# A change to a kernel

A Trainium2 kernel in raw Bass. Each change is traced through the code before it is run; then its result is given, and at the end why.

## The inputs

From the reference program:

~~~python
D_MODEL = 1024
BATCH = 1
SEQ = 2048
DEPTH = 2
N_MIXERS = 2
N_ATTN_LAYERS = (DEPTH + 1) // 2
N_REC_LAYERS = DEPTH // 2
HEAD_DIM = 64
N_HEADS = D_MODEL // HEAD_DIM
N_KV_HEADS = 2
GROUP = N_HEADS // N_KV_HEADS
ATTN_WIDTH = N_HEADS * HEAD_DIM
KV_WIDTH = N_KV_HEADS * HEAD_DIM
ATTN_IN = 2 * ATTN_WIDTH + 2 * KV_WIDTH
WINDOW = 128
ATTN_BLOCK = 128
ROPE_THETA = 500000.0
ROPE_DIM = HEAD_DIM // 4
REC_HEADS = 8
REC_KEY_DIM = 128
REC_VALUE_DIM = D_MODEL // REC_HEADS
FORGET_DIM = REC_HEADS * REC_KEY_DIM
REC_WIDTH = REC_HEADS * REC_VALUE_DIM
REC_IN = 2 * FORGET_DIM + 2 * REC_WIDTH
REC_CHUNK = 32
NORM_EPS = 1e-6
DEPTH_2 = 1
D_MIX = D_MODEL
GLA_HEADS = 4
GLA_DK = 64
GLA_DV = 128
GLA_KW = GLA_HEADS * GLA_DK
GLA_VW = GLA_HEADS * GLA_DV
GLA_GATE_RANK = 16
GLA_TAU = 16.0
GLA_CHUNK = 64
RWKV_HEAD = 64
RWKV_W = D_MIX - GLA_VW
RWKV_HEADS = RWKV_W // RWKV_HEAD
RWKV_DECAY_RANK = 64
RWKV_A_RANK = 64
RWKV_GN_EPS = 64e-5
GLA_IN = sum(GLA_SPLITS)
def setup_inputs(seed=0):
    out = dict(first_inputs(seed))
    for name, value in second_inputs(seed + 1).items():
        if name != "x":
            out[name + "_2"] = value
    return out
def setup_inputs(seed=0):
    import zlib
    import numpy as np
    out = dict(_drawn_inputs(seed))
    spreads = {}
    factors = {'attn_sinks': 5.612,
     'rec_gnorm_w': 3.957,
     'gla_gate_bias_2': 4.971,
     'gla_norm_w_2': 4.459,
     'rwkv_w_up_2': 4.257,
     'rwkv_a0_2': 6.77,
     'rwkv_k_k_2': 4.081,
     'rwkv_k_a_2': 3.382,
     'rwkv_ln_w_2': 4.76,
     'rwkv_ln_b_2': 22.312}
    for name, (base, spread) in spreads.items():
        noise = np.random.default_rng([zlib.crc32(name.encode()), seed]).standard_normal(out[name].shape)
        drawn = base * np.exp(spread * noise) if base else spread * noise
        out[name] = __import__('jax').numpy.asarray(drawn.astype(out[name].dtype))
    for name, factor in factors.items():
        out[name] = (out[name] * factor).astype(out[name].dtype)
    return out
~~~

## The kernel

This version passes the check below. Parts that the changes do not touch are left out, as marked.

~~~python
import itertools
from contextlib import ExitStack
import numpy as np
import concourse.bass as bass
from concourse import mybir
F32 = mybir.dt.float32
F32R = mybir.dt.float32r
I32 = mybir.dt.int32
I8 = mybir.dt.int8
ACT = mybir.ActivationFunctionType
ALU = mybir.AluOpType
AX = mybir.AxisListType
P = 128
T = 2048
D = 1024
NT = T // P
KC = D // P
G = 512
NG = T // G
# ... lines 20 to 50 left out
for _name, (_, _, _n) in VECTORS.items():
# ... lines 52 to 101 left out
class Steps:
    def __init__(self, sem, names, each):
        self.sem, self.names, self.each, self.n, self.base = sem, names, each, 0, 0
    def did(self, name):
        assert self.names[(self.n - self.base) % len(self.names)] == name, (name, self.names)
        self.n += 1
        return self.sem, self.each
    def by(self, name, unit=0):
        assert unit >= 0, (name, unit)
        return self.sem, self.each * (self.base + unit * len(self.names) + self.names.index(name) + 1)
    def end(self):
        return self.sem, self.each * self.n
class Banks:
    def __init__(self, aps):
        self.aps, self.order, self.place = aps, [], {}
    def take(self, *what):
        i = len(self.order)
        self.order.append(what)
        self.place[what] = self.aps[i % len(self.aps)]
        before = self.order[i - len(self.aps)] if i >= len(self.aps) else None
        return self.place[what], before
# ... lines 123 to 132 left out
    for _ in gen:
# ... lines 134 to 150 left out
class Core:
    def __init__(self, nc, ctx, ins, spans, at):
        self.nc, self.ctx, self.ins, self.table = nc, ctx, ins, None
        self.pe, self.act, self.dve, self.pool, self.sp = nc.tensor, nc.scalar, nc.vector, nc.gpsimd, nc.sync
        self.every, self.stores, self.known = [], [], {}
        self.before, self.freed, self.ready, self.moved, self.last_store, self.banks_free, self.head, self.fin = [], [], [], [], None, [], None, None
        self.bank = [ctx.enter_context(nc.psum_tensor(f"bank{i}", [P, 512], F32))[:, :] for i in range(8)]
# ... lines 158 to 160 left out
        self.hT, self.hT_cut = whole("hT"), self.second_name("hT_cut", KC * T, at_byte, KC)
        at_byte = nc.sbuf_base
        self.oT, self.oT_cut = whole("oT"), self.second_name("oT_cut", KC * T, at_byte, KC)
# ... lines 164 to 170 left out
        self.arena = sb("arena", self.arena_words)
# ... lines 172 to 206 left out
        self.before = [s.end() for s in self.every if s.n and s not in kept]
        self.every, self.used, self.table = list(kept), 0, None
    def settle(self, *engines):
        for e in engines:
            for s in self.before:
                e.wait_ge(*s)
# ... lines 213 to 236 left out
    b, before = banks.take(f"h{half}", tile)
# ... lines 238 to 241 left out
        ins = pe.transpose(b[:, j * P:(j + 1) * P], h[:, c * P:(c + 1) * P], k.c("ident"))
# ... lines 243 to 249 left out
def attention(k):
# ... lines 251 to 287 left out
    fb, banks = Banks(k.bank[0:4]), Banks(k.bank[4:8])
# ... lines 289 to 296 left out
    z_a, z_v = k.steps("z_tanh", "th"), k.steps("z_gated", "u", "o")
    l_v = k.steps("z_late", "m")
    set_v = k.steps("attention_columns", "nw", "zb", "hb")
# ... lines 300 to 422 left out
    def on_pe():
# ... lines 424 to 432 left out
        def fill():
            for m in range(NG * blocks):
                g, b = block_of(m)
                pair = []
# ... lines 437 to 479 left out
        def scores(u):
# ... lines 481 to 483 left out
            pair = []
# ... lines 485 to 496 left out
        def turn(u):
            t = u // 4
            pe.wait_ge(*d_v.by("p", u))
            for s in range(0 if t else 1, 2):
                b, before = banks.take(f"t{s}", u)
# ... lines 502 to 506 left out
        def sums(u):
            t, g, quad, _ = view(u)
            first = 0 if t else 1
            b, before = banks.take("o", u)
# ... lines 511 to 513 left out
            pair = probT4(u).rearrange("p s (j r) q -> p s r j q", r=2)
            for par in range(2):
                for s in range(first, 2):
                    ins = pe.matmul(b[64 * par:64 * par + 64, 0:2 * P], kv_of(t - 1 + s)[:, P + g * HD:P + (g + 1) * HD],
                                    pair[:, s, par, :, :], start=(s == first), stop=(s == 1))
            ins.then_inc(*o_pe.did("o"))
        in_turn(nb=nb, fill=fill, prep=prep, scores=scores, turn=turn, sums=sums)
    def on_act():
        def rounded(n):
            if n < NG * PAIRS:
# ... lines 524 to 530 left out
        def cut(g, c):
            if c == 0:
                a.wait_ge(*N["hT"].by("h1", 4 * g + 3))
                if g >= 2:
                    a.wait_ge(*ended(blocks * (g - 1) - 1))
            act(a, h_hi[g][:, c, :], k.hT[:, c, cols(g)], ACT.Copy).then_inc(*h_a.did("hi"))
        def tanh(m, i):
# ... lines 538 to 545 left out
            if n >= 2:
                a.wait_ge(*z_v.by("o", n - 2))
            k.tanh(th[n % 2], fb.at("z", n), bias=hb[:, f:f + 1], scale=0.5).then_inc(*z_a.did("th"))
        def lead():
            for n in range(LEAD):
                rounded(n)
        def fill():
            for n in range(TICKS):
                if n % 2 == 0:
                    rounded(n // 2 + LEAD)
# ... lines 556 to 558 left out
            for i in range(2):
                tanh(NG * blocks - 1, i)
        def angles():
            for i, out in enumerate((sn, cs)):
                a.wait_ge(*rope_v.by(f"r4{i}"))
                act(a, out, k.oT[:, 7, 3 * NT * RH:4 * NT * RH], ACT.Sin).then_inc(*rope_a.did(("sin", "cos")[i]))
        def prep(t):
            for half in range(2):
# ... lines 567 to 569 left out
                act(a, qT[:, half * 512:(half + 1) * 512], banks.at(f"q{half}", t), ACT.Copy).then_inc(*Qa.did(f"q{half}"))
            kv = banks.at("k", t)[:, 0:2 * P].rearrange("p (g t) -> p g t", g=2)
# ... lines 572 to 583 left out
        def turn(u):
            for s in range(0 if u >= 4 else 1, 2):
# ... lines 586 to 591 left out
                act(a, probT4(u)[:, s], banks.at(f"t{s}", u).rearrange("p (h q) -> p h q", h=QUAD),
                    ACT.Copy).then_inc(*(t1_a if s else t0_a).did("t"))
        def end(u):
            if u in (56, 57):
                fin.round_w()
# ... lines 597 to 603 stand in the diff
            s0 = 4 * (t % 4)
            pool.wait_ge(*N["dve"].by("mean", t))
            pool.tensor_tensor(st[:, s0 + 2:s0 + 3], st[:, s0 + 1:s0 + 2], k.eps_col(-0.5), ALU.pow).then_inc(*N["pool"].did("root"))
        def rest(n):
            if n < NG * PAIRS:
# ... lines 609 to 621 left out
    def on_dve():
        def angles():
            n = NT * RH
            pos, ang, turn, red = (k.oT[:, 7, i * n:(i + 1) * n] for i in range(4))
# ... lines 626 to 660 left out
        def nb(t):
            for half in range(2):
                keep_rows(k, N, banks, nw, t, half)
        def cut(g, c):
            v.wait_ge(*h_a.by("hi", KC * g + c))
            v.tensor_tensor(k.hT_cut[:, c, cols(g)], k.hT[:, c, cols(g)], h_hi[g][:, c, :], ALU.subtract).then_inc(*h_v.did("lo"))
        def kept(m, i):
# ... lines 668 to 684 left out
            out = z_late[:, f, :] if g == NG - 1 else k.oT[:, f, cols(g)]
            v.wait_ge(*z_a.by("th", n))
            ts(v, ub[n % 2], fb.at("z", n), zb[:, f:f + 1], ALU.add).then_inc(*z_v.did("u"))
            v.wait_ge(*z_v.by("u", n))
            stt(v, out, th[n % 2], 1.0, ub[n % 2], ALU.add, ALU.mult).then_inc(*z_v.did("o"))
            if g == NG - 1 and i == 1:
                gated.add(f // 2)
                if waiting[f // 2]:
                    t0, t1 = waiting[f // 2][0], waiting[f // 2][-1] + 1
                    o2 = k.oT[:, f - 1:f + 1, t0 * P:t1 * P]
                    v.wait_ge(*z_v.by("o", n))
                    v.wait_ge(*o_v.by("o", 4 * (t1 - 1) + f // 2))
                    v.tensor_tensor(o2, o2, z_late[:, f - 1:f + 1, t0 * P - 3 * G:t1 * P - 3 * G], ALU.mult).then_inc(*l_v.did("m"))
        def fill():
# ... lines 699 to 702 left out
            for i in range(2):
                kept(NG * blocks - 1, i)
# ... lines 705 to 742 left out
        def values(u):
            t, g, quad, _ = view(u)
            blk = 4 * g + 2 * quad
            out, bank = k.oT[:, blk:blk + 2, t * P:(t + 1) * P], banks.at("o", u)[:, 0:2 * P].rearrange("p (j q) -> p j q", j=2)
            if t // 4 < NG - 1:
                v.wait_ge(*z_v.by("o", KC * (t // 4) + blk + 1))
                v.wait_ge(*o_pe.by("o", u))
                v.tensor_tensor(out, bank, out, ALU.mult).then_inc(*o_v.did("o"))
            elif blk // 2 in gated:
                v.wait_ge(*z_v.by("o", KC * (NG - 1) + blk + 1))
# ... lines 753 to 758 left out
        def scores(u):
# ... lines 760 to 767 left out
            for par in range(2):
                for j in range(2):
                    h = 2 * j + par
                    m = v.tensor_tensor_reduce(
                        out=prob4(u)[:, h, lo:], in0=banks.at(f"s{par}", u)[:, j * 256 + lo:(j + 1) * 256],
# ... lines 773 to 776 left out
            ts(v, ng, mx, -1.0, ALU.mult).then_inc(*s_v.did("ng"))
            v.tensor_tensor(se, sinks[:, h0:h0 + QUAD], mx, ALU.subtract).then_inc(*s_v.did("se"))
# ... lines 779 to 785 stand in the diff
        v.tensor_copy(zb, k.cols("att_zb")).then_inc(*set_v.did("zb"))
        v.wait_ge(*set_v.by("zb"))
        ts(v, hb, zb, 0.5, ALU.mult).then_inc(*set_v.did("hb"))
        v.wait_ge(*set_v.by("hb"))
        in_turn(na=na, nb=nb, cut=cut, fill=fill, angles=angles, rope=rope, divide=divide, values=values, scores=scores, end=end)
# ... lines 791 to 796 stand in the diff
    on_act()
    on_pool()
    on_dve()
    k.ready = [Qpe.by("k", NT - 1), o_v.by("o", 7)]
def finish_layer(k, x_in, x_out, bias, post_w, next_w, last_w, h_out=None, head=None):
    fin, ready = k.fin, k.ready
    early = len(fin.freed)
# ... lines 804 to 810 left out
    part = fin.part
    banks = Banks(k.bank)
# ... lines 813 to 816 left out
        if s not in k.stores:
            k.stores.append(s)
# ... lines 819 to 825 stand in the diff
    y_names = ("y0", "y1")
    if bias is not None:
# ... lines 828 to 839 left out
    def last_use(i):
        return taken(*[what for n, what in enumerate(banks.order) if n % len(k.bank) == i][-1])
    def in_turn(cut, first, rest, ahead=None):
        for t in range(NT):
            if t + 2 < NT:
                cut(t + 2)
# ... lines 846 to 853 left out
    def on_sp():
# ... lines 855 to 877 left out
        while fin.loaded < KC:
            if fin.loaded == early:
                k.settle(sp)
            fin.load()
        for name, at, src in rows:
            sp.dma_start(at, src.unsqueeze(0).broadcast_to([P, D])).then_inc(*r_got.did("in"))
        in_turn(nothing, first, rest, ahead=lambda t: nxt.on_sp(t))
# ... lines 885 to 898 stand in the diff
                if before is not None:
                    pe.wait_ge(*taken(*before))
                for c in fin.order:
                    ins = fin.piece(t, c, n, b)
                ins.then_inc(*m_pe.did(f"m{n}"))
        def rest(t):
            if last_w is None:
                pe.wait_ge(*s_v.by("o", t))
                for half in range(2):
                    turn_rows(k, N, banks, junk, t, half, taken)
        in_turn(nothing, first, rest, ahead=lambda t: nxt.on_pe(t, last_use))
    def on_act():
        cut = fin.round_tile
        def rest(t):
            s0, y, x = 8 * (t % 2), y_at[t % 2], x_at[t % 2]
            if y_a is not None:
                for n in range(2):
                    a.wait_ge(*m_pe.by(f"m{n}", t))
                    if t >= 2 and n == 0:
                        a.wait_ge(*s_p.by("root1", t - 2))
                    act(a, y[:, n * 512:(n + 1) * 512], banks.at(f"m{n}", t), ACT.Copy).then_inc(*y_a.did(f"y{n}"))
# ... lines 920 to 924 left out
            a.wait_ge(*s_v.by("new", t))
# ... lines 926 to 936 stand in the diff
            fin.round_w()
        in_turn(cut, nothing, rest, ahead=lambda t: nxt.on_act(t))
    def on_pool():
        def cut(t):
            pool.wait_ge(*c_a.by("hi", t))
            pool.tensor_tensor(part(k.oT_cut, t), part(k.oT, t), part(k.hT_cut, t), ALU.subtract).then_inc(*c_p.did("lo"))
# ... lines 943 to 947 left out
        def rest(t):
# ... lines 949 to 955 stand in the diff
        def mean(t, which):
# ... lines 957 to 959 left out
        def rest(t):
            s0, y, x = 8 * (t % 2), y_at[t % 2], x_at[t % 2]
            if y_v is not None:
                for n in range(2):
                    v.wait_ge(*m_pe.by(f"m{n}", t))
                    if t >= 2 and n == 0:
                        v.wait_ge(*s_p.by("root1", t - 2))
                    v.tensor_tensor(y[:, n * 512:(n + 1) * 512], banks.at(f"m{n}", t), row["b"][:, n * 512:(n + 1) * 512],
# ... lines 968 to 985 left out
                v.wait_ge(*N["pe"].by("t1", t - 1))
# ... lines 987 to 993 stand in the diff
                k.settle(v)
            fin.rest_w()
# ... lines 996 to 1000 left out
    if head is not None:
        nxt = head(k, lambda t: m_pe.by("m1", t), lambda t: N["hT"].by("h1", t))
# ... lines 1003 to 1009 left out
    k.freed = [m_pe.end()]
    k.ready = [m_pe.end(), N["hT"].by("h1", 3)] if next_w is not None else []
    k.moved = [s.by("in") for s in h_kept] if h_out is not None else []
class FinishHead:
    def __init__(self, k, w_out, freed):
        self.k, self.w_out, self.freed = k, w_out, freed
        self.order = [c for c, _ in freed] + [c for c in range(KC) if c not in dict(freed)]
# ... lines 1017 to 1020 left out
        self.w_a, self.w_v = k.steps("wo_rounded", "hi"), k.steps("wo_rest", "lo")
# ... lines 1022 to 1029 stand in the diff
        n, c = self.loaded, self.order[self.loaded]
        if n < len(self.freed):
# ... lines 1032 to 1034 left out
    def round_w(self):
        c = self.order[self.rounded]
        self.k.act.wait_ge(*self.got[c].by("in"))
        act(self.k.act, self.wo_hi[:, c, :], self.wo[:, c, :], ACT.Copy).then_inc(*self.w_a.did("hi"))
        self.rounded += 1
    def rest_w(self):
        v, c = self.k.dve, self.order[self.rests]
        v.wait_ge(*self.w_a.by("hi", self.rests))
        v.tensor_tensor(self.wo_lo[:, c, :], self.wo[:, c, :], self.wo_hi[:, c, :], ALU.subtract).then_inc(*self.w_v.did("lo"))
        self.rests += 1
# ... lines 1045 to 1057 stand in the diff
                       (self.wo_hi[:, c, sl], self.wo_lo[:, c, sl]), start=(c == self.order[0]), stop=(c == self.order[-1]))
    def products(self, count):
        pe = self.k.pe
        for _ in range(count):
            i, n = divmod(len(self.halves), 2)
            if not self.halves:
                for done in self.bank_waits:
                    pe.wait_ge(*done)
                pe.wait_ge(*self.c_v.by("lo"))
            if n == 0:
                pe.wait_ge(*self.w_v.by("lo", i))
            self.halves.append(self.piece(0, self.order[i], n, self.k.bank[n]))
        return self.halves
class RecurrenceHead:
    def __init__(self, k, products_of, rows_of):
        self.k, self.products_of, self.rows_of = k, products_of, rows_of
        self.order = ((1, "f"), (0, "q"))
        self.got = {i: k.loads(f"wr{i}_loaded") for i, _ in self.order}
        self.rounded = {i: k.steps(f"wr{i}_rounded", "hi") for i, _ in self.order}
        self.rest = {i: k.steps(f"wr{i}_rest", "lo") for i, _ in self.order}
        self.h_a, self.h_v = k.steps("h_rounded", "hi"), k.steps("h_rest", "lo")
        self.products = k.steps("front_products", "f", "q", "z", "v")
        self.kept = [*self.got.values(), *self.rounded.values(), *self.rest.values(), self.h_a, self.h_v, self.products]
        column = lambda ap, n: ap[:, :, n * P:(n + 1) * P]
        self.raw = {i: column(k.oT, 2 * n) for n, (i, _) in enumerate(self.order)}
        self.lo = {i: column(k.oT_cut, 2 * n) for n, (i, _) in enumerate(self.order)}
        self.hi = {i: column(k.oT_cut, 2 * n + 1) for n, (i, _) in enumerate(self.order)}
        self.h_hi, self.h, self.h_lo = k.oT_cut[:, :, 2 * G:3 * G], k.hT[:, :, 0:G], k.hT_cut[:, :, 0:G]
    def on_sp(self, t):
        if t == 5:
            self.k.sp.wait_ge(*self.products_of(3))
            for i, _ in self.order:
                src = self.k.columns_of(self.k.ins["rec_w_in"][0], i * D, RK)
                self.k.sp.dma_start(self.raw[i], src).then_inc(*self.got[i].did("in"))
    def on_act(self, t):
        a = self.k.act
        if t in (7, 8):
            i = self.order[t - 7][0]
            a.wait_ge(*self.got[i].by("in"))
            act(a, self.hi[i], self.raw[i], ACT.Copy).then_inc(*self.rounded[i].did("hi"))
# ... lines 1098 to 1103 left out
    def on_pool(self, t):
        pool = self.k.pool
        if 8 <= t < 12:
            i = self.order[(t - 8) // 2][0]
            if t % 2 == 0:
                pool.wait_ge(*self.rounded[i].by("hi"))
# ... lines 1110 to 1118 left out
            v.tensor_tensor(self.h_lo[:, c, :], self.h[:, c, :], self.h_hi[:, c, :], ALU.subtract).then_inc(*self.h_v.did("lo"))
    def on_pe(self, t, last_use):
# ... lines 1121 to 1123 left out
        for n, (i, name) in enumerate(self.order):
# ... lines 1125 to 1131 left out
            ins.then_inc(*self.products.did(name))
def recurrence(k):
    freed, head, banks_free = k.freed, k.head, k.banks_free
    early = [i for i, _ in head.order]
# ... lines 1136 to 1150 left out
    sel, sel_at = k.room(width // 4).bitcast(I8), k.oT[:, 0:4, G:G + width // 4]
# ... lines 1152 to 1157 left out
    UN = 2 * len(visits)
    unit = lambda u: (visits[u // 2][1], 2 * visits[u // 2][0] + u % 2)
    hi_of = lambda g: (k.oT_cut if g < NG // 2 else k.hT_cut)[:, :, ((g + NG // 2) % NG) * G:((g + NG // 2) % NG + 1) * G]
# ... lines 1161 to 1166 left out
    w_a = own(lambda i: k.steps(f"wr{i}_rounded", "hi"), head.rounded)
    w_p = own(lambda i: k.steps(f"wr{i}_rest", "lo"), head.rest)
    h_a, h_v = head.h_a, head.h_v
    set_v = k.steps("bounds_prepared", "sel", "lb0", "lb1", "gn", "half", "max", "x0", "x1", "sum", "rc", "share", "bb", "nb", "least", "ab")
    set_a = k.steps("bounds_exp", "l0", "l1")
    Fpe = head.products
    fb.take("f", 0)
    fb.take("q", 0)
    Fa = k.steps("front_scalar", "thf", "thq", "lg", "thz", "dx", "v")
    Fv = k.steps("front_vector", "q", "k", "b", "z", "e1", "e2")
    Fp = k.steps("front_pool", "d")
    Bpe = k.steps("back_products", "diag", "l0", "l1", "l2", "vt", *(f"l{l}" for l in range(3, LEVELS)), "kt", "ds", "o", "norm")
    Ba = k.steps("back_scalar", *(f"dx{l}" for l in range(1, 6)), "vt", "dx6", "eb", "dk", "sq", "ln", "rs")
# ... lines 1180 to 1187 left out
    def taken_back(kind, u):
        at = {"diag": (Bv, "diag"), "vt": (Ba, "vt"), "kt": (Bv, "kt"), "ds": (Bv, "st3"), "o": (Bv, "on"), "norm": (Ba, "ln")}
# ... lines 1190 to 1193 left out
        for u in range(UN):
            merge((front(u + 1) if u + 1 < UN else None, 33), (back(u), 28))
# ... lines 1196 to 1202 stand in the diff
    def on_sp():
        def load(i, visit):
# ... lines 1205 to 1208 left out
        for done in freed:
            sp.wait_ge(*done)
        for i, _ in pieces:
            if i not in early:
                load(i, 0)
        k.before.append(k.last_store())
        k.settle(sp)
# ... lines 1216 to 1220 left out
    def on_pe():
        def project(i, name, u):
            h, g = unit(u)
            hi, lo = (head.hi[i], head.lo[i]) if u < 2 and i in early else (w_hi[i], w_lo[i])
            b, before = fb.take(name, u)
# ... lines 1226 to 1229 left out
            for c in range(KC):
                if h == 0 and i == 1:
                    pe.wait_ge(*h_v.by("lo", g * KC + c))
                ins = product(pe, b, (hi[:, c, :], lo[:, c, :]), (hi_of(g)[:, c, :], k.hT_cut[:, c, cols(g)]),
# ... lines 1234 to 1237 left out
        def front(u):
            for i, name in pieces:
                if u or i not in early:
# ... lines 1241 to 1243 left out
        def back(u):
            h, g = unit(u)
            q, kk, vv = q_at[u % 2], k_at[u % 2], v_at[u % 2]
            for _ in range(6):
                yield
            b, before = kb.take("diag", u)
            pe.wait_ge(*Fv.by("q", u))
            if before is not None:
                pe.wait_ge(*taken_back(*before))
            for i in range(G // LOW):
                own, sl = slice(i % 4 * LOW, (i % 4 + 1) * LOW), slice(i * LOW, (i + 1) * LOW)
                ins = pe.matmul(b[own, sl], kk[:, sl], q[:, sl], start=True, stop=True)
            ins.then_inc(*Bpe.did("diag"))
            for l in range(LEVELS):
                H = 1 << l
                if l == 3:
                    b, before = kb.take("vt", u)
# ... lines 1261 to 1270 left out
                b, before = kb.take(f"s{l}", u)
# ... lines 1272 to 1284 left out
                if u == UN - 1 and l in (0, 3, 4):
                    fin.products(1 if l else 4)
# ... lines 1287 to 1290 left out
            b, before = kb.take("kt", u)
# ... lines 1292 to 1300 left out
            b, before = kb.take("ds", u)
            pe.wait_ge(*Bv.by("kt", u))
            pe.wait_ge(*Ba.by("vt", u))
# ... lines 1304 to 1311 left out
            b, before = kb.take("o", u)
# ... lines 1313 to 1328 left out
            b, before = kb.take("norm", u)
            pe.wait_ge(*Ba.by("sq", u))
# ... lines 1331 to 1338 left out
    def place_states():
        i = 0
        for u in range(UN):
            h, g = unit(u)
            for j in range(4):
                if j == 3 and g == NG // 2 - 1:
# ... lines 1345 to 1348 left out
    def old_state(u, j):
        h, g = unit(u)
# ... lines 1351 to 1354 left out
        return kept[:, h * RK:(h + 1) * RK] if g == NG // 2 else places[u - 1, 3]
    def on_act():
# ... lines 1357 to 1359 left out
        def round_h(g, c, after=None):
            if after is not None:
                a.wait_ge(*Fpe.by("v", after))
            act(a, hi_of(g)[:, c, :], k.hT[:, c, cols(g)], ACT.Copy).then_inc(*h_a.did("hi"))
        def front(u):
            h, g = unit(u)
            visit = u // 2
            for t in range(33):
# ... lines 1368 to 1396 left out
                if 25 <= t and turns(u) is not None:
                    round_h(turns(u), t - 25, u - 1 if u else None)
# ... lines 1399 to 1402 left out
        def level(u, l):
            a.wait_ge(*Bp.by(f"d{l}", u))
            act(a, d_of(u, l - 1), d_of(u, l - 1), ACT.Exp).then_inc(*Ba.did(f"dx{l}"))
        def back(u):
            h, g = unit(u)
# ... lines 1408 to 1411 left out
            for l in range(LEVELS):
                if l + 2 < LEVELS:
                    level(u, l + 2)
                    yield
                    if l == 3:
                        a.wait_ge(*Bpe.by("vt", u))
                        act(a, v_at[u % 2], kb.at("vt", u), ACT.Copy).then_inc(*Ba.did("vt"))
                elif l + 2 == LEVELS:
                    if u:
                        a.wait_ge(*Bv.by("st3", u - 1))
                    act(a, eb_at, b_at[u % 2], ACT.Exp).then_inc(*Ba.did("eb"))
                    a.wait_ge(*Bp.by("dk", u))
                    act(a, d_of(u, 6), d_of(u, 6), ACT.Exp).then_inc(*Ba.did("dk"))
# ... lines 1425 to 1428 left out
            if u == UN - 2:
                fin.round_w()
                fin.round_w()
                a.wait_ge(*Fpe.by("v", UN - 2))
# ... lines 1433 to 1438 stand in the diff
            act(a, e_of(u, 6), kb.at("o", u), ACT.Square).then_inc(*Ba.did("sq"))
            if u == UN - 2:
                fin.round_w()
# ... lines 1442 to 1444 left out
            k.ln(d_of(u, 7), kb.at("norm", u), bias=k.eps_col(4 * EPS), scale=1.0 / P).then_inc(*Ba.did("ln"))
            a.wait_ge(*Ba.by("ln", u))
            act(a, d_of(u, 7), d_of(u, 7), ACT.Exp, scale=-0.5).then_inc(*Ba.did("rs"))
            yield
        for i, _ in pieces:
# ... lines 1450 to 1455 stand in the diff
        act(a, l1, l1, ACT.Exp).then_inc(*set_a.did("l1"))
        in_turn(front, back)
    def on_pool():
# ... lines 1459 to 1517 left out
        for i, _ in pieces:
            for quarter in range(4):
                if i not in early:
                    split(i, 0, quarter)
        k.settle(pool)
        in_turn(front, back)
    def on_dve():
        def rest_h(g, c):
            v.wait_ge(*h_a.by("hi", g * KC + c))
            v.tensor_tensor(k.hT_cut[:, c, cols(g)], k.hT[:, c, cols(g)], hi_of(g)[:, c, :],
                            ALU.subtract).then_inc(*h_v.did("lo"))
        def front(u):
            h, g = unit(u)
            q, kk, b, z = q_at[u % 2], k_at[u % 2], b_at[u % 2], z_at[u % 2]
            for t in range(33):
# ... lines 1533 to 1543 left out
                if t == 27:
                    v.wait_ge(*Fa.by("dx", u))
                    v.wait_ge(*Fv.by("b", u))
                    halves(u, 0, e0_at, e0_at, Fv, "e1", "e2")
                if 25 <= t and turns(u) is not None:
                    rest_h(turns(u), t - 25)
                yield
        def halves(u, l, e, d, s, first, second):
# ... lines 1552 to 1555 left out
        def level(u, l):
            v.wait_ge(*Ba.by(f"dx{l}", u))
            halves(u, l, e_of(u, l - 1), d_of(u, l - 1), Bv, f"e1_{l}", f"e2_{l}")
        def back(u):
            h, g = unit(u)
# ... lines 1561 to 1564 left out
            for l in range(LEVELS):
# ... lines 1566 to 1569 left out
                elif l + 2 == LEVELS:
                    d = d_of(u, 6)
                    v.wait_ge(*Ba.by("eb", u))
                    v.tensor_tensor(qt_at, q, eb_at, ALU.mult).then_inc(*Bv.did("qt"))
                    v.wait_ge(*Ba.by("dk", u))
# ... lines 1575 to 1583 left out
                                  data=kb.at(f"s{l}", u)[:, 0:G // 2].rearrange("p (n i) -> p n i", i=H)).then_inc(*Bv.did(f"s{l}"))
                yield
# ... lines 1586 to 1592 stand in the diff
            v.wait_ge(*Bpe.by("ds", u))
            for j in range(4):
# ... lines 1595 to 1603 left out
            if u == UN - 2:
                fin.rest_w()
                fin.rest_w()
# ... lines 1607 to 1612 stand in the diff
            if u == 0:
                v.wait_ge(*Fpe.by("q", 1))
# ... lines 1615 to 1620 stand in the diff
        v.tensor_copy(l0, k.cols("lb0")).then_inc(*set_v.did("lb0"))
        v.tensor_copy(l1, k.cols("lb1")).then_inc(*set_v.did("lb1"))
# ... lines 1623 to 1641 left out
        v.tensor_tensor(ab, ab, bb, ALU.add).then_inc(*set_v.did("ab"))
        in_turn(front, back)
# ... lines 1644 to 1649 stand in the diff
    on_act()
    on_pool()
    on_dve()
    k.ready = [Fpe.by("v", UN - 2), Bv.by("out", UN // 2 - 1)]
def gla(k):
# ... lines 1655 to 1681 left out
    units = [(g, p) for g in range(NG) for p in range(2)]
    UN = len(units)
    cols_of = lambda g: slice(g * G, (g + 1) * G)
    lo_of = lambda g, c: k.hT_cut[:, c, cols_of(g)]
    hi_of = lambda g, c: k.hT_cut[:, c, cols_of(g // 2 if g == 2 else 0)] if g else k.oT_cut[:, c // 2, T // 2 + c % 2 * G:T // 2 + (c % 2 + 1) * G]
    kinds = ("k", "q", "z0", "z1")
    first_col = {"z0": (GLA_Z, 2 * P), "z1": (GLA_Z + P, 2 * P), "k": (GLA_K, P), "q": (GLA_Q, P)}
# ... lines 1689 to 1696 left out
    set_v = k.steps("gla_columns", "bias", "gn", "half", "allow", "st")
# ... lines 1698 to 1701 left out
    Fpe = k.steps("gla_front_products", "g", "v0", "v1", "k", "q", "z0", *(f"z1_{c}" for c in range(KC - 1)), "z1")
    Fa = k.steps("gla_front_scalar", "abs", "ex", "lp", "eb", "en", "v0", "es", "v1", "th0", "th1")
    Fv = k.steps("gla_front_vector", "low", "gate", "b", "ki", "ks", "q", "z0", "z1")
    Fp = k.steps("gla_front_pool", "es")
    Bpe = k.steps("gla_back_products", "kt", "s", "d", "o", "n0", "n1")
    Ba = k.steps("gla_back_scalar", "kt", "sq0", "sq1", "ln0", "rs0", "ln1", "rs1")
    Bv = k.steps("gla_back_vector", "s0", "s1", "st0", *(f"st{i}" for i in range(1, 9)), "on0", "out0", "on1", "out1")
    def taken_front(kind, n):
        if kind == "low":
            return l_a.by("low", n)
        at = {"z0": (Fv, "z0"), "z1": (Fv, "z1"), "g": (Fv, "low"), "q": (Fv, "q"), "k": (Fv, "ks"), "v0": (Fa, "v0"), "v1": (Fa, "v1")}
        s, name = at[kind]
        return s.by(name, n)
    def taken_back(kind, u):
        at = {"kt": (Ba, "kt"), "s0": (Bv, "s0"), "s1": (Bv, "s1"), "d0": (Bv, "st8"), "d1": (Bv, "st8"),
              "o0": (Bv, "on0"), "o1": (Bv, "on1"), "n0": (Ba, "ln0"), "n1": (Ba, "ln1")}
        s, name = at[kind]
        return s.by(name, u)
    def in_turn(cut, front, gates, back):
        rounds = 10
        run(cut(0))
        run(front(0))
        for u in range(UN):
# ... lines 1725 to 1727 left out
            for n in range(rounds):
                next(late, None)
                while went * rounds < (n + 1) * ticks:
# ... lines 1731 to 1736 left out
    def on_sp():
# ... lines 1738 to 1749 left out
        for done in freed:
            sp.wait_ge(*done)
# ... lines 1752 to 1767 left out
    def on_pe():
# ... lines 1769 to 1832 left out
        def back(u):
# ... lines 1834 to 1849 left out
            pe.wait_ge(*Ba.by("kt", u))
# ... lines 1851 to 1878 left out
            for h in range(2):
                b = back_bank(f"n{h}", u)
                pe.wait_ge(*Ba.by(f"sq{h}", u))
# ... lines 1882 to 1885 left out
    def on_act():
# ... lines 1887 to 1906 left out
        def round_h(g, c):
            if g in (1, 2):
                a.wait_ge(*Fpe.by("z1" if c == KC - 1 else f"z1_{c}", 2 * g - 1))
            act(a, hi_of(g, c), k.hT[:, c, cols_of(g)], ACT.Copy).then_inc(*h_a.did("hi"))
        def cut(g):
            for c in range(KC):
                round_h(g, c)
                yield
# ... lines 1915 to 1919 left out
        def front(u):
            g, p = units[u]
            def gate():
                a.wait_ge(*Fpe.by("g", u))
                if u:
                    a.wait_ge(*Fv.by("z1", u - 1))
# ... lines 1926 to 1957 left out
        def gates(u):
            g, p = units[u]
            turns = p == 1 and g + 1 < NG
# ... lines 1961 to 1966 left out
            if u == UN - 1:
                fin.round_w()
                fin.round_w()
            for c in range(KC):
                if c == 0:
                    split(index("z1", u) + 1)
                if turns:
                    round_h(g + 1, c)
                yield
            if u == UN - 1:
# ... lines 1977 to 1982 stand in the diff
            a.wait_ge(*Bpe.by("kt", u))
            act(a, kt_at, kb.at("kt", u), ACT.Copy).then_inc(*Ba.did("kt"))
# ... lines 1985 to 1987 left out
            for h in range(2):
                if u:
                    a.wait_ge(*Bv.by(f"out{h}", u - 1))
                act(a, n_at[h], kb.at(f"o{h}", u), ACT.Square).then_inc(*Ba.did(f"sq{h}"))
            yield
            yield
            for h in range(2):
                a.wait_ge(*Bpe.by(f"n{h}", u))
                k.ln(n_at[h], kb.at(f"n{h}", u), bias=k.eps_col(EPS), scale=1.0 / P).then_inc(*Ba.did(f"ln{h}"))
                a.wait_ge(*Ba.by(f"ln{h}", u))
                act(a, n_at[h], n_at[h], ACT.Exp, scale=-0.5).then_inc(*Ba.did(f"rs{h}"))
# ... lines 1999 to 2001 left out
        k.settle(a)
        run(cut(0))
        low_kept(0)
        a.wait_ge(*set_v.by("st"))
        in_turn(lambda g: cut(g) if g else nothing(), front, gates, back)
    def on_pool():
# ... lines 2008 to 2037 left out
        def gates(u):
            yield from block("z0", u, range(4, KC))
            yield from block("z1", u)
        wide_split(0, range(KC))
        split(0)
        k.settle(pool)
# ... lines 2044 to 2046 left out
    def on_dve():
# ... lines 2048 to 2050 left out
        def rest_h(g, c):
            v.wait_ge(*h_a.by("hi", g * KC + c))
            v.tensor_tensor(lo_of(g, c), k.hT[:, c, cols_of(g)], hi_of(g, c), ALU.subtract).then_inc(*h_v.did("lo"))
        def cut(g):
            v.wait_ge(*l_pe.by("low", g))
            for c in range(KC):
                rest_h(g, c)
                yield
# ... lines 2059 to 2090 left out
        def gates(u):
            g, p = units[u]
            def gated(h):
                v.wait_ge(*Fa.by(f"th{h}", u))
                stt(v, k.oT[:, 2 * p + h, cols_of(g)], tz, 1.0, fb.at(f"z{h}", u), ALU.add, ALU.mult).then_inc(*Fv.did(f"z{h}"))
            yield from ticks(8)
            gated(0)
            if u == UN - 1:
                fin.rest_w()
                fin.rest_w()
            if p == 1 and g + 1 < NG:
                yield from cut(g + 1)
            else:
                yield from ticks(8)
            if u == UN - 1:
                fin.rest_tile()
            gated(1)
        def back(u):
# ... lines 2109 to 2128 left out
            for h in range(2):
                yield
                v.wait_ge(*Ba.by(f"rs{h}", u))
# ... lines 2132 to 2134 left out
                stt(v, k.oT[:, 2 * p + h, cols_of(g)], n_at[h], gn, k.oT[:, 2 * p + h, cols_of(g)], ALU.mult, ALU.mult).then_inc(*Bv.did(f"out{h}"))
        k.settle(v)
        v.memset(wg, 0.0).then_inc(*gate_v.did("wg"))
        v.memset(up, 0.0).then_inc(*gate_v.did("up"))
        run(cut(0))
# ... lines 2140 to 2148 left out
        ins.then_inc(*set_v.did("st"))
        in_turn(lambda g: cut(g) if g else nothing(), front, gates, back)
# ... lines 2151 to 2156 stand in the diff
    on_pool()
    on_dve()
    k.ready = [Fpe.by("z1", UN - 1), Bv.by("out1", 1)]
def delta_rule(k, h_saved):
# ... lines 2161 to 2165 left out
    spare = k.oT[:, 0:4, :].rearrange("p c t -> p (c t)")
# ... lines 2167 to 2198 left out
    groups = [(g, p) for g in range(NG) for p in range(4)]
    UN, SN = len(groups), 2 * len(groups)
    half = lambda i: slice(64 * i, 64 * i + 64)
    cols_of = lambda g: slice(g * G, (g + 1) * G)
    lo_of = lambda g, c: k.hT_cut[:, c, cols_of(g)]
    hi_of = lambda g, c: k.hT_cut[:, c, cols_of(g // 2 if g == 2 else 0)] if g else k.oT_cut[:, 4 + c // 2, T // 2 + c % 2 * G:T // 2 + (c % 2 + 1) * G]
# ... lines 2205 to 2216 left out
    blocks = [("w", g, None) if p is None else (kind, g, p) for g in range(NG)
# ... lines 2218 to 2224 left out
    h_got = [k.loads(f"h{g}_moved") for g in range(NG)]
    w_a, w_p = k.steps("wd_rounded", "hi"), k.steps("wd_rest", "lo")
    h_a, h_v = k.steps("h_rounded", "hi"), k.steps("h_rest", "lo")
    set_v = k.steps("delta_columns", "cols", "nm", "half", "kh", "k1", "left", *(f"kept{i}" for i in range(4)))
    g_pe, g_a, g_v = k.steps("gates_products", "w"), k.steps("gates_scalar", "0", "1", "2", "tanh"), k.steps("gates_vector", "w")
    Fpe = k.steps("d_front_products", "k", "w0", "a0", "r", "ss", "v", "z_0", "z_1", "bn", *(f"z_{c}" for c in range(2, KC - 1)), "z")
    Fa = k.steps("d_front_scalar", "k0", "k1", "k2", "w0", "a0", "gl", "kat", "av", "sq", "r0", "r1", "r2", "ln", "rs",
                 "al", "eb", "en", "end", "v0", "v1", "v2", "z")
    Fv = k.steps("d_front_vector", "k", "b", "kp", "r", "max", "kk", "rkp", "al0", "al1", "rho0", "rho1", "v", "be", "ka", "bn", "z")
# ... lines 2234 to 2253 left out
    def in_turn(cut, solve, scores, carry, front, carry_first=0):
# ... lines 2255 to 2285 left out
    def on_sp():
        for done in freed:
            sp.wait_ge(*done)
# ... lines 2289 to 2302 left out
    def on_pe():
# ... lines 2304 to 2462 left out
        def carry(s):
            b = bank(cb, "c", s)
            for i in range(4):
# ... lines 2466 to 2468 left out
                else:
                    pe.wait_ge(*Vv.by("u1", s))
                    pe.wait_ge(*(Cv.by("s3", s - 1) if s % 2 else Cv.by("s3", s - 7) if s >= 8 else set_v.by("kept3")))
# ... lines 2472 to 2492 left out
    def on_act():
# ... lines 2494 to 2507 left out
        def round_h(g, c):
            if c == 0:
                a.wait_ge(*moved[0 if g % 2 else g // 2])
            if g in (1, 2):
                a.wait_ge(*Fpe.by("z" if c == KC - 1 else f"z_{c}", 4 * g - 1))
            act(a, hi_of(g, c), k.hT[:, c, cols_of(g)], ACT.Copy).then_inc(*h_a.did("hi"))
        def cut(g):
            for c in range(KC):
                round_h(g, c)
                yield
# ... lines 2518 to 2525 left out
        def front(i):
# ... lines 2527 to 2550 left out
                act(a, ends[u % 4], eb.rearrange("p (n t) -> p n t", t=CH)[:, :, CH - 1], ACT.Copy).then_inc(*Fa.did("end"))
# ... lines 2552 to 2557 stand in the diff
                yield from block("k", g, p)
# ... lines 2559 to 2576 left out
            else:
                yield from block("v", g, p, {2: roots, 5: decays})
                keep("v")
                turn = p == 3 and g + 1 < NG
                yield from block("z", g, p, {c: (lambda c=c: round_h(g + 1, c)) for c in range(KC)} if turn else {})
# ... lines 2582 to 2619 left out
        split(0)
        for done in ready:
# ... lines 2622 to 2628 stand in the diff
            if n < len(blocks):
                pool.wait_ge(*w_a.by("hi", n))
# ... lines 2631 to 2665 left out
        k.settle(pool)
        in_turn(nothing, nothing, nothing, nothing, front)
    def on_dve():
        def rest_h(g, c):
            if c == 0:
                v.wait_ge(*moved[g])
            v.wait_ge(*h_a.by("hi", g * KC + c))
            v.tensor_tensor(lo_of(g, c), k.hT[:, c, cols_of(g)], hi_of(g, c), ALU.subtract).then_inc(*h_v.did("lo"))
        def cut(g):
            for c in range(KC):
                rest_h(g, c)
                yield
        def block(mid={}, turn=None):
            for c in range(KC):
                if c in mid:
                    mid[c]()
                if turn is not None:
                    rest_h(turn, c)
                yield
        def front(i):
# ... lines 2686 to 2739 left out
            else:
# ... lines 2741 to 2745 left out
                stt(v, k.oT[:, 4 + p, cols_of(g)], tz, 1.0, fb.at("z", u), ALU.add, ALU.mult).then_inc(*Fv.did("z"))
# ... lines 2747 to 2797 left out
        def carry(s):
# ... lines 2799 to 2819 left out
            stt(v, k.oT[:, 4 + p, tok], y_at, 0.5, k.oT[:, 4 + p, tok], ALU.mult, ALU.mult).then_inc(*Cv.did("out"))
            yield
        for done in ready:
            v.wait_ge(*done)
# ... lines 2824 to 2869 left out
    arrays, ins = {}, {}
# ... lines 2871 to 2873 left out
        ins[name] = nc.dram_tensor(f"in_{name}", a.shape, mybir.dt.from_np(a.dtype), kind="ExternalInput").ap()
# ... lines 2875 to 2878 left out
        ins[name] = nc.dram_tensor(name, a.shape, mybir.dt.from_np(a.dtype), kind="ExternalInput").ap()
# ... lines 2880 to 2886 left out
~~~

## The check

Each version is built for the chip and then run in the instruction-level simulator with its race detector on. The run must end, and the outputs must be finite and agree with the reference within bounds. A version can fail by a data race, a semaphore race, a deadlock, NaN or inf, wrong values, a read of memory that it has not written, or a refusal by the build. The simulator fills memory that was never written with NaN and refuses most reads of bytes that still belong to an earlier tile. The race detector takes semaphore waits and drains, with what follows from them, as order. Queue order serves between TensorE's matmuls and transposes, except in the row-tile case below; on another engine it does not order a compute instruction's write after an earlier compute instruction's read, whatever the distance. It also counts as data races, when nothing orders them, two engines on one PSUM bank and 32-partition quadrant, reads included; two matmuls from different row tiles of one tiling mode into one bank and quadrant; and two Pool instructions in which different Q7 cores both read or both write the same 16 partitions, the cores being counted from each operand's start partition. A wait on an engine's compute instruction covers its earlier compute instructions. Most reads of SBUF or PSUM bytes last written under another tensor's name are refused, padding included.

## Change 1, to the kernel above

~~~diff
--- before.py
+++ after.py
@@ -597,7 +597,8 @@
             if u == 58:
                 a.wait_ge(*Qpe.by("k", NT - 1))
                 a.wait_ge(*o_v.by("o", 7))
-                fin.round_tile(0)
+            if u in (58, 59):
+                fin.round_tile(u - 58)
         in_turn(na=na, lead=lead, cut=cut, fill=fill, angles=angles, prep=prep, scores=scores, turn=turn, end=end)
     def on_pool():
         def na(t):
@@ -779,7 +780,7 @@
         def end(u):
             if u in (57, 58):
                 fin.rest_w()
-            if u == 59:
+            if u in (59, 60):
                 fin.rest_tile()
         gated, waiting = set(), [[] for _ in range(4)]
         v.tensor_copy(nw, k.cols("pre0")).then_inc(*set_v.did("nw"))
@@ -791,6 +792,7 @@
     k.fin = fin = FinishHead(k, k.ins["attn_w_out"][0], [(c, Qpe.by("k", 7)) for c in range(2)] + [
         (c, f_pe.by("p", NG * PAIRS - 9 + 2 * c)) for c in range(2, 5)])
     fin.bank_waits = [z_v.by("u", NG * KC - 4 + i) for i in range(2)]
+    fin.bank_waits_1 = [z_v.by("u", NG * KC - 2 + i) for i in range(2)]
     k.settle(pe, a, v, pool, sp)
     on_sp()
     on_pe()
@@ -819,7 +821,7 @@
     h_kept = [k.loads(f"h{g}_moved") for g in range(NG)] if h_out is not None else None
     k.every = [s for s in k.every if h_kept is None or s not in h_kept]
     c_a, c_v, c_p = fin.c_a, fin.c_v, k.steps("o_rest", "lo")
-    cut_by = lambda t: c_p.by("lo", t - 1) if t else c_v.by("lo")
+    cut_by = lambda t: c_p.by("lo", t - 2) if t >= 2 else c_v.by("lo", t)
     nw_ok = k.steps("norm_weights", "set")
     m_pe = k.steps("out_products", "m0", "m1")
     squares = ("sq0", "sq1") if post_w is not None else ("sq1",)
@@ -885,14 +887,26 @@
     def on_pe():
         def first(t):
             if t == 0:
-                for n in range(2):
-                    banks.take(f"m{n}", t)
-                done = fin.products(2 * KC - len(fin.halves))
+                pair = [banks.take(f"m{n}", i)[0] for i in range(2) for n in range(2)][2:]
+                fin.products(2 * early - len(fin.halves))
+                for done in fin.bank_waits_1:
+                    pe.wait_ge(*done)
+                pe.wait_ge(*cut_by(1))
+                for c in fin.order[:early]:
+                    for n in range(2):
+                        fin.piece(1, c, n, pair[n])
+                done = fin.products(2 * (KC - early))
                 for n in range(2):
                     done[n - 2].then_inc(*m_pe.did(f"m{n}"))
+                for c in fin.order[early:]:
+                    for n in range(2):
+                        ins = fin.piece(1, c, n, pair[n])
+                        if c == fin.order[-1]:
+                            ins.then_inc(*m_pe.did(f"m{n}"))
+                k.settle(pe)
                 return
             if t == 1:
-                k.settle(pe)
+                return
             pe.wait_ge(*cut_by(t))
             for n in range(2):
                 b, before = banks.take(f"m{n}", t)
@@ -926,11 +940,8 @@
             act(a, y, x, ACT.Square, accum=st[:, s0 + 4:s0 + 5]).then_inc(*s_a.did("sq1"))
         for done in ready:
             a.wait_ge(*done)
-        if not fin.tile_rounded:
-            cut(0)
-        for _ in range(min(2, early - fin.rounded)):
-            fin.round_w()
-        cut(1)
+        for t in range(fin.tiles_rounded, 2):
+            cut(t)
         while fin.rounded < KC:
             if fin.rounded == early:
                 k.settle(a)
@@ -949,7 +960,6 @@
             if post_w is not None:
                 root(t, 0)
             root(t, 1)
-        cut(1)
         k.settle(pool)
         in_turn(cut, nothing, rest, ahead=lambda t: nxt.on_pool(t))
     def on_dve():
@@ -987,7 +997,7 @@
             ts(v, junk, x, st[:, s0 + 6:s0 + 7], ALU.mult).then_inc(*s_v.did("o"))
             for half in range(2):
                 keep_rows(k, N, banks, nw, t, half)
-        if not fin.tile_rest:
+        while fin.tiles_rest < 2:
             fin.rest_tile()
         while fin.rests < KC:
             if fin.rests == early:
@@ -1022,8 +1032,8 @@
         self.c_a, self.c_v = k.steps("o_rounded", "hi"), k.steps("o_first_rest", "lo")
         self.kept = [*self.got, self.w_a, self.w_v, self.c_a, self.c_v]
         self.loaded = self.rounded = self.rests = 0
-        self.tile_rounded = self.tile_rest = False
-        self.halves, self.bank_waits = [], []
+        self.tiles_rounded = self.tiles_rest = 0
+        self.halves, self.bank_waits, self.bank_waits_1 = [], [], []
     def part(self, ap, t):
         return ap[:, :, t * P:(t + 1) * P]
     def load(self):
@@ -1045,13 +1055,14 @@
     def round_tile(self, t):
         k = self.k
         act(k.act, self.part(k.hT_cut, t), self.part(k.oT, t), ACT.Copy).then_inc(*self.c_a.did("hi"))
-        self.tile_rounded = True
+        self.tiles_rounded += 1
     def rest_tile(self):
         k, v = self.k, self.k.dve
-        v.wait_ge(*self.c_a.by("hi", 0))
-        v.tensor_tensor(self.part(k.oT_cut, 0), self.part(k.oT, 0), self.part(k.hT_cut, 0),
+        t = self.tiles_rest
+        v.wait_ge(*self.c_a.by("hi", t))
+        v.tensor_tensor(self.part(k.oT_cut, t), self.part(k.oT, t), self.part(k.hT_cut, t),
                         ALU.subtract).then_inc(*self.c_v.did("lo"))
-        self.tile_rest = True
+        self.tiles_rest += 1
     def piece(self, t, c, n, b):
         k, sl = self.k, slice(n * 512, (n + 1) * 512)
         return product(k.pe, b, (self.part(k.hT_cut, t)[:, c, :], self.part(k.oT_cut, t)[:, c, :]),
@@ -1196,7 +1207,7 @@
     pieces = ((1, "f"), (0, "q"), (3, "z"), (2, "v"))
     name_of = dict(pieces)
     def turns(u):
-        return unit(u + 1)[1] if u + 1 < UN and unit(u + 1)[0] == 0 else None
+        return unit(u + 1)[1] if 0 < u < UN - 1 and unit(u + 1)[0] == 0 else None
     th = lambda u, i: th_at[(3 * u + i) % 2]
     d_of = lambda u, i: d_at[(8 * u + i) % 3]
     e_of = lambda u, i: e_at[(7 * u + i) % 3]
@@ -1433,6 +1444,7 @@
                 a.wait_ge(*Bv.by("out", UN // 2 - 1))
                 fin.round_tile(0)
             if u == UN - 1:
+                fin.round_tile(1)
                 fin.round_w()
                 fin.round_w()
             a.wait_ge(*Bpe.by("o", u))
@@ -1450,6 +1462,8 @@
             if i not in early:
                 split(i, 0)
         k.settle(a)
+        for c in range(KC):
+            round_h(1, c)
         a.wait_ge(*set_v.by("x0"))
         act(a, l0, l0, ACT.Exp).then_inc(*set_a.did("l0"))
         a.wait_ge(*set_v.by("x1"))
@@ -1586,7 +1600,7 @@
             v.wait_ge(*Bpe.by("kt", u))
             v.tensor_copy(kt_at, kb.at("kt", u)).then_inc(*Bv.did("kt"))
             if u == UN - 1:
-                fin.rest_w()
+                fin.rest_tile()
             for _ in range(4):
                 yield
             bs = kb.at("ds", u)
@@ -1607,6 +1621,8 @@
                 fin.rest_tile()
             if u >= UN - 2:
                 fin.rest_w()
+            if u == UN - 1:
+                fin.rest_w()
             v.wait_ge(*Ba.by("rs", u))
             v.tensor_tensor(e_of(u, 6), kb.at("o", u), d_of(u, 7), ALU.mult).then_inc(*Bv.did("on"))
             v.wait_ge(*Bv.by("on", u))
@@ -1615,6 +1631,8 @@
             stt(v, k.oT[:, h, cols(g)], e_of(u, 6), gn, z, ALU.mult, ALU.mult).then_inc(*Bv.did("out"))
             yield
         k.settle(v)
+        for c in range(KC):
+            rest_h(1, c)
         v.wait_ge(*t_got.by("in"))
         v.wait_ge(*sel_got.by("in"))
         v.tensor_copy(sel.rearrange("p (a n) -> p a n", a=4), sel_at).then_inc(*set_v.did("sel"))
@@ -1644,6 +1662,7 @@
     k.fin = fin = FinishHead(k, k.ins["rec_w_out"][0], [(i, Fpe.by(name, UN - 1)) for i, name in pieces] + [
         (4, Bv.by("dk", UN - 1)), (6, Bpe.by("o", UN - 1))])
     fin.bank_waits = [Fa.by("thf", UN - 1), Fv.by("q", UN - 1)]
+    fin.bank_waits_1 = [Fv.by("z", UN - 1), Fa.by("v", UN - 1)]
     place_states()
     on_sp()
     on_pe()
@@ -1977,6 +1996,7 @@
                 a.wait_ge(*Fpe.by("z1", u))
                 a.wait_ge(*Bv.by("out1", 1))
                 fin.round_tile(0)
+                fin.round_tile(1)
             gated(1)
         def back(u):
             yield
@@ -2151,6 +2171,7 @@
     k.fin = fin = FinishHead(k, k.ins["w_out_2"][0], [(c, Fpe.by("v1", UN - 1)) for c in range(2)] + [
         (2 + (BN - 4 + i) % 3, Fpe.by(kinds[i], UN - 1)) for i in (1, 2, 3)])
     fin.bank_waits = [Fv.by("q", UN - 1), Fv.by("z0", UN - 1)]
+    fin.bank_waits_1 = [Fv.by("z1", UN - 1), Ba.by("ln0", UN - 1)]
     on_sp()
     on_pe()
     on_act()
@@ -2552,6 +2573,8 @@
             if i % 2 == 0:
                 if p == 0:
                     yield from block("w", g, None)
+                    if u == 0:
+                        a.wait_ge(*set_v.by("kept3"))
                     shifted("w", fb.at("w", g), 12, 12, g_a, "", Fv.by("v", u - 1) if u else None, g_pe.by("w", g))
                     a.wait_ge(*g_v.by("w", g))
                     k.tanh(wa[0:64, :], wa[0:64, :]).then_inc(*g_a.did("tanh"))
@@ -2622,7 +2645,6 @@
             a.wait_ge(*done)
         run(cut(0))
         k.settle(a)
-        a.wait_ge(*set_v.by("kept3"))
         in_turn(nothing, solve, scores, carry, front)
     def on_pool():
         def split(n):
~~~

### Trace

1. The hunks in order.
- Attention ScalarE `end`: `round_tile(1)` added at u = 59 (reads `oT` tokens 128:256, writes `hT_cut` there, increments `c_a`).
- Attention VectorE `end`: second `rest_tile` at u = 60 (`oT_cut`, `c_v`).
- `bank_waits_1` for attention, recurrence and gla.
- `cut_by`: tiles 0 and 1 from `c_v`, tile t ≥ 2 from `c_p` unit t − 2.
- Finish TensorE `first(0)`: tile 1 goes into banks 2 and 3 early; `k.settle(pe)` moves to the end of t = 0.
- Finish ScalarE, Pool, VectorE: cuts run by counters; Pool's `cut(1)` is removed.
- `FinishHead`: flags become counters.
- Recurrence: `turns(0)` is None; `round_h(1, c)` and `rest_h(1, c)` run before the loop; `round_tile(1)` at UN − 1; a `rest_w` and a `rest_tile` trade places.
- Gla: `round_tile(1)` after `round_tile(0)`.
- Delta rule: the `kept3` wait on ScalarE moves to after `block("w")` of u = 0.

2. Counters. ScalarE increments `c_a` for tile 0, tile 1, then t + 2, so `c_a.by("hi", t)` still names tile t. Pool's first cut is tile 2 and is its first increment, which equals `c_p.by("lo", 0)`. Tile 15 is unit 13. `c_v` reaches 2 in every layer through `while fin.tiles_rest < 2`. In gla ScalarE rounds both tiles, and VectorE does the second rest in the finish. The numbering holds.

3. `m_pe` order. `did` is called m0, m1 (tile 0), then m0, m1 at `fin.order[-1]` (tile 1), giving values 1 to 4. MATMULs complete in program order (the Trainium skill, "TensorE: Matmul & The Clock Gate"), and tile 0's last pieces are issued before tile 1's. `banks.take` runs m0/0, m1/0, m0/1, m1/1, which is banks 0 to 3, the same places as before. Each group has a bank to itself, with `start` at `order[0]`.

4. Does `products` count correctly? With early = 5, attention has 0 halves, so `products(10)` then `products(6)` gives 16. Recurrence has early = 6 and halves 4 + 1 + 1 = 6 from the printed call, so `products(6)` then `products(4)` gives 16. Tile 1's pieces use weights that `w_v.by("lo", i)` has already covered on TensorE. Can `cut_by(1)` hang? In the finish VectorE's `rest_tile` precedes the late `rest_w` calls, and ScalarE's cuts precede `settle(a)`. The removed "two `round_w` before `cut(1)`" only reorders work. No cycle appears.

5. Attention tile 1 rounding. `round_tile(1)` reads `oT` tile 1, written by `values` u = 4..7. The wait `o_v.by("o", 7)` at u = 58 covers four units per tile for tiles 0 and 1. The write to `hT_cut` follows `Qpe.by("k", NT - 1)`, the same line `k.ready` used for the old `cut(1)`. The waits stay on the ScalarE queue ahead of u = 59. `rest_tile` waits on `c_a.by("hi", 1)` and inherits that order for its `oT_cut` write. This check closes.

6. Attention banks 2 and 3. The last two z units are 30 and 31 (NG·KC = 32), and `bank_waits_1` names `z_v.by("u", 30)` and `z_v.by("u", 31)`. ScalarE's tanh also reads `fb.at("z", n)`, but VectorE's `u` step follows `z_a.by("th", n)`. Both readers are covered, provided z 28..31 sit in banks 0..3; the takes are left out.

7. Recurrence banks. `fb` takes f, q, z, v per unit. `bank_waits` ties f to bank 0 and q to bank 1, so z and v are in banks 2 and 3, read last by `Fv z` and `Fa v`. The definition of `fb` is left out. The recurrence `round_tile(1)` sits at `back(UN - 1)` after the waits at UN − 2 (`Fpe v`, `Bv out` unit UN/2 − 1), which equal `k.ready`. For g ≥ 2, `hi_of` lies in `hT_cut` columns 0:1024, and the last unit with g = 2 would read tokens 128:256. `k.ready` held the same waits for the old `cut(1)`, and units alternate 2·x + u % 2 in g, so UN − 2 has g = 2 (columns 0:512) and UN − 1 has g = 3 (columns 512:1024). The wait on UN − 2 closes it.

8. VectorE weight rests in the recurrence. At UN − 2: two rests, `rest_tile` (its condition is left out), and one more rest, against three `round_w` at UN − 2. At UN − 1: `rest_tile` (tile 1), then two rests, against ScalarE's `round_tile(1)` and two rounds. TensorE's in-layer products need `w_v` up to i = 2, which is supplied at UN − 2. If the unseen `rest_tile` condition is u == UN − 2, the counter gives tile 0 then tile 1. `c_v.by("lo")` at l = 0 of UN − 1 requires tile 0 by then, which agrees with that reading.

9. Early `round_h(1, c)`. It writes `hi_of(1)` = `oT_cut` columns 1536:2048 and reads `hT` columns 512:1024. Before the change it ran late in `front(0)` with `after=None`, so its order came from `k.settle(a)`, which still precedes it. `k.before` holds the ends of the finish's `m_pe` and `hT` step groups, so the finish's TensorE reads of tiles 12..15 and the `hT` writes are covered. The head's areas are `oT_cut` columns 0:512 and 1024:1536, which are disjoint from it. `h_a` values 9..16 follow the head's 1..8. `rest_h(1, c)` follows `k.settle(v)` and `h_a`. `turns(0)` was `unit(1)` = g 1, so the work is the same. Does a hang arise? VectorE's rests wait only on ScalarE, which is past its settle before it waits for `x0`.

10. Gla banks. The waits are q for bank 0, z0 for bank 1 and z1 for bank 2, consistent with a three-bank front rotation. Bank 3 is tied to `Ba.by("ln0", UN - 1)`, meaning n0 of the last unit. Back takes per unit are kt, s0, s1, d0, d1, o0, o1, n0, n1 = 9. With five back banks 3..7 and 8 units, n0 of unit 7 has index 63 + 7 = 70, and 70 mod 5 = 0, which is bank 3. n1 at 71 lands in bank 4. `taken_back` names `ln0` as the release of n0. The `kb` definition is left out, but the arithmetic fits. `round_tile(1)` follows `Fpe z1` and `Bv out1` unit 1, the same waits as `k.ready`.

11. A delta-rule finish, if there is one. No `FinishHead` line is printed in `delta_rule`; if one is left out, its `bank_waits_1` defaults to empty. Tile 1 now writes banks 2 and 3 before `k.settle(pe)`. What orders this against the last readers of those banks? `products` waits on `bank_waits` and `w_v`. If `freed` is empty, early = 0, `products(0)` waits for nothing, tile 1's pieces come after all of tile 0, and `w_v` follows `k.settle(v)` at `rests == early`, which orders everything. With early > 0 and no second list, a bank race is possible. No hunk adds a list for this layer, and no `fin.round_w` call is printed in `delta_rule`. For early = 0, `cut_by(1)` comes first, and ScalarE cuts after `ready`, so there is no hang. The deciding lines are not printed.

12. The moved `kept3` wait. ScalarE now runs `block("w")` of u = 0, the weight rounding, before it; the body is left out. `shifted`, the first printed reader of the kept state, still follows the wait. At i = 0 both `i % 2 == 0` and p == 0 hold, so the wait is reached.

13. Weighing. No printed line shows a certain fault. The riskiest new access is tile 1's early write into banks 2 and 3. It is closed by `for done in fin.bank_waits_1: pe.wait_ge(*done)` in three layers. A race in step 11's case or in step 12 is possible but not shown. The forecast is that the version passes.

Verdict before the run: it passes the check (chance of passing: 66 in 100).

### Result

The version failed with a data race.

~~~text
RaceCondition: Single-core race (core 0)
READ(arena) without proper synchronization with prior op WRITE(arena) which is DVE instruction #1706, but this READ is only synchronized with DVE instructions through #1705.
Prior Instruction I-22238 : DVE TensorScalarPtr wait:S[front_scalar]>=3 out=[dt.float32@arena_set+9216:[[23784, 128], [1, 512]]] in=[dt.float32@arena_set+14336:[[23784, 128], [1, 512]], dt.float32@arena_set+23656:[[23784, 128], [1, 1]], dt.float32@arena_set+23640:[[23784, 128], [1, 1]]] op0=AluOpType.mult reverse0=False op1=AluOpType.add reverse1=False apply_transpose=False is_tensor_scalar_addr=False is_scalar_tensor_tensor=False is_tensor_tensor_scan=False negate_second_output=False  update:S[front_vector]++1
Current Instruction I-11267 :  PE Matmult wait:S[front_vector]>=1 out=[dt.float32@bank4_set:[[512, 32], [1, 32]]] in=[dt.float32@arena_set+8192:[[23784, 128], [1, 32]], dt.float32@arena_set+9216:[[23784, 128], [1, 32]]] start_tensor_calc=True stop_tensor_calc=True tile_size=(128, 32) tile_position=(0, 0) 
~~~

## Trying a fix

In the recurrence's `back(0)` the `diag` matmul into bank4 reads `kk` at arena+9216 after only `Fv.by("q", 0)`, which is front_vector>=1. `Fv` runs "q", "k", so VectorE #1706, the writer of 9216, is step 2, and the wait reaches only #1705. Before the change `rest_h(1, c)` ran in VectorE's `front(0)` from t = 25, likely after `k`; TensorE's `front(1)` waits for `h_v` 9 to 16, merged ahead of `diag`, therefore likely covered `k` by accident. The hoisted `rest_h(1, c)` loop and `turns(0)` = None removed that cover. Later units likely get it from `back(u - 1)`. The reader must wait for `k` itself, which also covers `q`; moving the rests back would undo the change. No other printed read shows the slip.

~~~diff
--- before.py
+++ after.py
@@ -1259,5 +1259,5 @@
                 yield
             b, before = kb.take("diag", u)
-            pe.wait_ge(*Fv.by("q", u))
+            pe.wait_ge(*Fv.by("k", u))
             if before is not None:
                 pe.wait_ge(*taken_back(*before))
~~~

The wait becomes front_vector>=2 at u = 0 and covers both operands of `diag`. No count moves, and no cycle appears: `k` of unit u is issued in VectorE's `front(u)`, a round before TensorE's `back(u)`. The risk is a second access in units 0 and 1 that leaned on the same late `h_v` waits, such as a ScalarE rewrite in `front(1)`, or a fault in a later layer, since the run stopped in the recurrence. Passing is the likelier outcome. Chance of passing: 66 in 100.

The patched version passed the check.

The run confirms the wait for `k` at `diag`; the patched version was not run on a chip. It is a cure: the one line that differs makes `diag` wait for the write that the message names. "The reader must wait for `k` itself" is too strict: any wait ahead of `diag` on something ordered after `k` would order it too. "Would undo the change" holds only for the recurrence hunks that hoist the g = 1 work. That the `h_v` waits stood ahead of `diag` before the change, and what covers `k` in later units, is inferred across left-out lines.

## Why change 1 failed

The rule that decides is the check's own: a wait on an engine's compute instruction covers its earlier compute instructions, never a later one, so a wait for "q" cannot order "k".

The short wait also stands in the passing kernel. There VectorE's rests for g = 1 from c = 2 on follow `e1`, hence `k`, in `front(0)`, and `back` yields six times before `diag`, so the `h_v` waits likely came first.

A chip is exposed too: the Trainium skill, "Trainium Architecture — The Big Picture", states that engines synchronize only through semaphores, so TensorE can read stale keys (not run).

The trace in hindsight. Step 9 stopped short at "`turns(0)` was `unit(1)` = g 1, so the work is the same." The instructions are the same, but not the order that their increments give. The step checked the inputs and outputs of the moved `round_h` and `rest_h` and never asked what else TensorE's wait on `h_v` covered at the old place. Steps 4 and 8 looked at `back(u)` on TensorE only for its `fin.products` calls; no step visited its `diag` lines, which are printed.

The counts of steps 2, 4, 7 and 9 recount correctly as far as the lines are printed; the values of g in steps 7 and 9 assume the left-out `visits`. Step 1 is wrong that a `rest_w` and a `rest_tile` trade places: the `rest_tile` at UN − 1 is new, and only the `rest_w` moves later. Step 8 is wrong that the condition of `rest_tile` is left out: line 1607 in the diff directly follows the printed lines 1604 to 1606, so it stands under `if u == UN - 2:`, as the step then supposed.

Step 13's forecast was false: it took tile 1's write into banks 2 and 3 for the riskiest access, but the fault lay in `diag`. Step 12 calls `shifted` a reader of the kept state, which no printed line shows. The possible race of step 12 stands unchanged in the patched version, so the check did not find it; that settles nothing about the chip.

To carry over. When a change moves instructions that increment a semaphore earlier in an engine's queue, list the reads and writes that used to precede them there. For each access on a waiting engine that depends on one of these, check that some wait ahead of it still orders it, directly or through another engine, in every unit, the first included.
